# A change to a kernel

A Trainium2 kernel in raw Bass for eight cores. Each change is traced through the code before it is run; then its result is given, and at the end why.

## The inputs

From the reference program:

~~~python
D_MODEL = 1024
BATCH = 1
SEQ = 1024
DEPTH = 1
HEAD_DIM = D_MODEL // 16
ATTN_HEADS = 8
ATTN_KV_HEADS = 2
ATTN_GROUP = ATTN_HEADS // ATTN_KV_HEADS
ATTN_WIDTH = ATTN_HEADS * HEAD_DIM
KV_WIDTH = ATTN_KV_HEADS * HEAD_DIM
WINDOW = 128
BLOCK = 128
ROPE_THETA = 10000.0
POOL_WINDOWS = (2, 4, 8, 16)
POOL_GROUPS = 4
POOL_WIDTH = D_MODEL - ATTN_WIDTH
POOL_CH = POOL_WIDTH // POOL_GROUPS
MIX_WIDTH = ATTN_WIDTH + POOL_WIDTH
IN_WIDTH = ATTN_WIDTH + 2 * KV_WIDTH + POOL_WIDTH
PEER_HEADS = 8
PEER_N_KEYS = 128
PEER_N_EXPERTS = PEER_N_KEYS * PEER_N_KEYS
PEER_TOPK = 16
PEER_QDIM = 256
PEER_HALF = PEER_QDIM // 2
PEER_CHUNK = 128
DEEPNORM_ALPHA = (2.0 * DEPTH) ** 0.25
DEEPNORM_BETA = (8.0 * DEPTH) ** -0.25
LN_EPS = 1e-5
kernel_name = "hybrid_swa_sink_pool_peer_deepnorm_adaln"
_drawn_inputs = setup_inputs
def setup_inputs(seed: int = 0) -> dict:
    key = jax.random.key(seed)
    ks = jax.random.split(key, 20)
    def nrm(k, shape, s):
        return jax.random.normal(k, shape, jnp.float32) * s
    col_scale = jnp.concatenate([
        jnp.ones((ATTN_WIDTH + KV_WIDTH,), jnp.float32),
        jnp.full((KV_WIDTH + POOL_WIDTH,), DEEPNORM_BETA, jnp.float32)])
    return {
        "x": nrm(ks[0], (BATCH, SEQ, D_MODEL), 1.0),
        "c": nrm(ks[1], (BATCH, D_MODEL), 1.0),
        "w_ada": nrm(ks[2], (DEPTH, D_MODEL, 6 * D_MODEL), 0.1 * D_MODEL ** -0.5),
        "b_ada": nrm(ks[3], (DEPTH, 6 * D_MODEL), 0.02),
        "w_in": nrm(ks[4], (DEPTH, D_MODEL, IN_WIDTH), D_MODEL ** -0.5) * col_scale,
        "attn_sinks": nrm(ks[5], (DEPTH, ATTN_HEADS), 1.0),
        "w_pool": nrm(ks[6], (DEPTH, POOL_GROUPS, POOL_CH, POOL_CH), POOL_CH ** -0.5),
        "pool_scale": 1.0 + nrm(ks[7], (DEPTH, POOL_WIDTH), 0.02),
        "w_out": nrm(ks[8], (DEPTH, MIX_WIDTH, D_MODEL), DEEPNORM_BETA * MIX_WIDTH ** -0.5),
        "ln1_g": 1.0 + nrm(ks[9], (DEPTH, D_MODEL), 0.02),
        "ln1_b": nrm(ks[10], (DEPTH, D_MODEL), 0.02),
        "w_pq": nrm(ks[11], (DEPTH, D_MODEL, PEER_HEADS * PEER_QDIM), D_MODEL ** -0.5),
        "peer_k1": nrm(ks[12], (DEPTH, PEER_N_KEYS, PEER_HALF), PEER_HALF ** -0.5),
        "peer_k2": nrm(ks[13], (DEPTH, PEER_N_KEYS, PEER_HALF), PEER_HALF ** -0.5),
        "peer_u": nrm(ks[14], (DEPTH, PEER_N_EXPERTS, D_MODEL), D_MODEL ** -0.5),
        "peer_v": nrm(ks[15], (DEPTH, PEER_N_EXPERTS, D_MODEL), DEEPNORM_BETA),
        "ln2_g": 1.0 + nrm(ks[16], (DEPTH, D_MODEL), 0.02),
        "ln2_b": nrm(ks[17], (DEPTH, D_MODEL), 0.02),
    }
def setup_inputs(seed=0):
    import zlib
    import numpy as np
    out = dict(_drawn_inputs(seed))
    spreads = {}
    factors = {'attn_sinks': 8.0, 'pool_scale': 3.447, 'ln2_g': 2.86, 'ln2_b': 2.874}
    for name, (base, spread) in spreads.items():
        noise = np.random.default_rng([zlib.crc32(name.encode()), seed]).standard_normal(out[name].shape)
        drawn = base * np.exp(spread * noise) if base else spread * noise
        out[name] = __import__('jax').numpy.asarray(drawn.astype(out[name].dtype))
    for name, factor in factors.items():
        out[name] = (out[name] * factor).astype(out[name].dtype)
    return out
~~~

## The kernel

This version passes the check below. Parts that the changes do not touch are left out, as marked.

~~~python
from contextlib import ExitStack
import concourse.bass as bass
from concourse import mybir
ALU = mybir.AluOpType
ACT = mybir.ActivationFunctionType
AX = mybir.AxisListType
F32 = mybir.dt.float32
U32 = mybir.dt.uint32
CORES = 8
P = 128
D = 1024
DC = D // P
NB = 512
HD = 64
HALF = HD // 2
HEADS, KV_HEADS = 8, 2
QW, KVW = HEADS * HD, KV_HEADS * HD
ROTATED = HEADS + KV_HEADS
POOLS = (2, 4, 8, 16)
PG = len(POOLS)
PW = D - QW
QKV_W = QW + 2 * KVW
IN_W = QKV_W + PW
PEER_HEADS, KEYS, TOPK = 8, 128, 16
HALF_Q = 128
STEPS = PEER_HEADS * TOPK
FIRST = 2
ALPHA = 2.0 ** 0.25
EPS = 1e-5
NEG = -1e30
LOWEST = -3.0e38
RECTS = ((0, 2, 16), (2, 5, 5), (5, 8, 2), (8, 16, 1))
CAND = sum((a1 - a0) * w for a0, a1, w in RECTS)
SHIFT1, SCALE1, GATE1, SHIFT2, SCALE2, GATE2 = range(6)
KIND_ORDER = (SCALE1, SHIFT1, GATE1, SCALE2, SHIFT2, GATE2)
PIECE_J = 2
PIECES = DC // PIECE_J
ROWS = ("ln1_g", "ln1_b", "ln2_g", "ln2_b", GATE1, SCALE2, SHIFT2, GATE2)
ROW = {name: n for n, name in enumerate(ROWS)}
C_IDENT = 0
C_COUNT = C_IDENT + P
C_WIDTH = C_COUNT + CAND
M_MASK = 0
M_BAND = M_MASK + 2 * P
M_COS = M_BAND + PG * 2 * P
M_SIN = M_COS + 2 * HALF
M_WIDTH = M_SIN + 2 * HALF
PREV, OWN = 0, 1
OUT_PARTS = (slice(0, 5 * P), slice(5 * P, D))
SLOT = 2 * D
TILE = P // 2
PAIRED = 120
FOLD_AT = PAIRED + 4
HOT = 16
PER_SLOT = 2
HOT_SLOTS = HOT // PER_SLOT
RING = 15
NORM_AT = 105
UP, PICK, DOWN, MOD = "up", "pick", "down", "modulation"
UP_AFTER = (7, 7, 13, 19, 23, 29, 33, 39)
DOWN_AFTER = tuple(k | 1 for k in range(103, 103 + 2 * HOT_SLOTS, 2))
EARLY_MODS = 2
MOD_AFTER = (65, 71)
GATE_AT = MOD_AFTER[-1] + 3
EARLY_ROUTES, SECOND_ROUTE = 2, 3
ROUTE_AFTER = dict(zip(range(EARLY_ROUTES, PEER_HEADS), (8, 16, 24, 32, 40, 48)))
SOFT_AFTER = {21: (2, 3), 37: (4, 5), 52: (6, 7)}
SHARE_AFTER = {23: (2, 3), 39: (4, 5), 54: (6, 7)}
HALVES_AFTER, TURN_AT, SPREAD_FROM = 54, 55, 57
PAIRS_BY_QUERY = {7: 4}
PICKS_BY_QUERY = 2 * sum(PAIRS_BY_QUERY.values())
SOFT_BY_QUERY = {3: 0}
GELU_AT = UP_AFTER[-1] + 3
ORDERS = (0, 24)
MIXED_FROM = 2
H2_AT = (17,)
INDEX_AT = {11: (2, 3, 0), 19: (3, 2, 1), 27: (4, 3, 2), 35: (5, 2, 3), 43: (6, 2, 3), 51: (7, 2, 3)}
GATES_AT = {25: (2, 3, 2), 41: (4, 2, 3), 55: (6, 3, 4)}
BATCH, GROUP = 4, 32
BATCHES, GROUPS, PER_GROUP = P // BATCH, P // GROUP, GROUP // BATCH
ROW_BUFS = 4
WEIGHT_LAG = 3
COLD = float(KEYS * KEYS)
def ring_order():
    order = [(UP, n) for n, k in enumerate(UP_AFTER) if k < 0]
    for k in range(STEPS):
        order.append((PICK, k))
        order += [(UP, n) for n, after in enumerate(UP_AFTER) if after == k]
        order += [(DOWN, n) for n, after in enumerate(DOWN_AFTER) if after == k]
        order += [(MOD, n) for n, after in enumerate(MOD_AFTER) if after == k]
    return order
ORDER = ring_order()
TURN = {event: n for n, event in enumerate(ORDER)}
def spread_after(b):
    return SPREAD_FROM + 1 * b // 1
def order_of(k):
    return (k // 2 + 1) % len(ORDERS) if k >= MIXED_FROM * TOPK else 0
def arrived(turn):
    return 16 * sum({PICK: 1, MOD: 0}.get(ORDER[n][0], PER_SLOT) for n in range(turn % RING, turn + 1, RING))
def on_vector(kind, n):
    return kind in (SCALE1, SHIFT1, GATE1, SCALE2) or (kind == SHIFT2 and n < PIECES - 1)
def pieces_used(kind, n):
    order = [(k, m) for k in KIND_ORDER for m in range(PIECES) if on_vector(k, m) == on_vector(kind, n)]
    return order.index((kind, n)) + 1
def of_block(tensor, a):
    return tensor.rearrange("p (x a y) -> p x a y", a=4, y=8)[:, :, a, :]
def of_order(tensor, n):
    return tensor.rearrange("p (b f) -> p b f", f=2 * len(ORDERS))[:, :, 2 * (n - 1):2 * n]
def of_mixed(tensor):
    return tensor.rearrange("p (b f) -> p b f", f=2 * len(ORDERS))[:, :, 0:2 * (len(ORDERS) - 1)]
class Chain:
    def __init__(self, eng, sem):
        self.eng, self.sem, self.n = eng, sem, 0
    def step(self, ins):
        ins.then_inc(self.sem, 1)
        self.n += 1
    def wait(self):
        self.eng.wait_ge(self.sem, self.n)
    def link(self, ins):
        self.step(ins)
        self.wait()
def build(nc, d):
    with ExitStack() as ctx:
        sb = lambda n, s, t=F32: ctx.enter_context(nc.sbuf_tensor(n, s, t))
        sem = lambda n: ctx.enter_context(nc.semaphore(n))
        spare = sb("spare", [P, SLOT])
        early, win = sb("early", [P, 4 * SLOT]), sb("w_in_then_mix_then_wpq", [P, 5 * SLOT])
        wout, wada = sb("w_out_then_wpq", [P, 4 * SLOT]), sb("w_ada_pieces", [P, PIECES, PIECE_J, D])
        hT = early[:, 0:2048].rearrange("p (j t) -> p j t", j=DC)
        acc_a, acc_b, acc_c, acc_d = early[:, 2048:3072], early[:, 3072:4096], early[:, 6144:7168], early[:, 7168:8192]
        ln1 = early[:, 4096:6144].rearrange("p (a n) -> p a n", a=2)
        fold = early[:, 6144:8192].rearrange("p (a n) -> p a n", a=2)
        w_qkv, w_pin = (win[:, a:b].rearrange("p (j n) -> p j n", j=DC) for a, b in ((0, DC * QKV_W), (DC * QKV_W, DC * IN_W)))
        w_out = wout[:, :].rearrange("p (j n) -> p j n", j=DC)
        in_slot = [win[:, n * SLOT:(n + 1) * SLOT] for n in range(5)]
        out_slot = [wout[:, n * SLOT:(n + 1) * SLOT] for n in range(4)]
        ada_slot = [wada[:, n, :, :].rearrange("p j n -> p (j n)") for n in range(PIECES)]
        wpq = [s.rearrange("p (j n) -> p j n", j=DC) for s in (*ada_slot[0:3], *in_slot)]
        slots = [ada_slot[3], early[:, 3 * SLOT:4 * SLOT], spare[:, :], *ada_slot[0:3], in_slot[0], out_slot[0], *out_slot[2:4], out_slot[1], *in_slot[1:5]]
        hot_w = early[:, 0:HOT * P].rearrange("p (c t) -> p c t", c=HOT)
        uT = early[:, HOT * P:HOT * P + 2 * D].rearrange("p (b j e) -> p b j e", b=2, j=DC)
        one_col = early[:, HOT * P:HOT * P + 2 * GROUP * HOT].rearrange("p (b t c) -> p b t c", b=2, t=GROUP)
        ln2 = early[:, HOT * P:HOT * P + 2 * D].rearrange("p (a n) -> p a n", a=2)
        one_row = early[:, HOT * P + 2 * GROUP * HOT:HOT * P + 2 * GROUP * HOT + ROW_BUFS * BATCH * P].rearrange("p (b t e) -> p b t e", b=ROW_BUFS, t=BATCH)
        h2_last = early[:, 3 * SLOT - D:3 * SLOT]
        at = [0]
        def mix_buffer(width):
            at[0] += width
            return win[:, at[0] - width:at[0]]
        s_all = mix_buffer(HEADS * 2 * P).rearrange("p (h k) -> p h k", h=HEADS)
        rot_a, rot_b, qk = (mix_buffer((ROTATED + KV_HEADS) * HD) for _ in range(3))
        qT = mix_buffer(QW).rearrange("p (j t) -> p j t", t=P)
        kT = mix_buffer(2 * P).rearrange("p (b t) -> p b t", b=2)
        pin = mix_buffer(2 * PW).rearrange("p (b n) -> p b n", b=2)
        at[0] = DC * QKV_W
        pT = mix_buffer(HEADS * 2 * P).rearrange("p (n t) -> p n t", t=P)
        mixT = mix_buffer(D).rearrange("p (j t) -> p j t", j=DC)
        pooledT = mix_buffer(PW)
        v = sb("v", [P, 2, KVW])
        const, mix_const = sb("const", [P, C_WIDTH]), sb("mix_const", [P, M_WIDTH])
        ident, count = const[:, C_IDENT:C_IDENT + P], const[:, C_COUNT:C_COUNT + CAND]
        c_col, c_act, c_rep = sb("c_col", [P, DC]), sb("c_act", [P, DC]), sb("c_rep", [P, DC, P])
        b_col, mod_col = sb("b_col", [P, 2, DC]), sb("mod_col", [P, 2, DC])
        rows, pick_row, ones = sb("rows", [len(ROWS), D]), sb("pick_row", [len(ROWS), len(ROWS), P]), sb("ones", [P, P])
        gate = sb("gate", [P, D])
        x, z, h2 = sb("x", [P, D]), sb("z", [P, D]), sb("h2", [P, D])
        h2T, keysT = sb("h2T", [P, DC, P]), sb("keysT", [P, 2, KEYS])
        sink, small, w_pool, pool_col = sb("sink", [P, HEADS]), sb("small", [P, 5, HEADS]), sb("w_pool", [P, PG, P]), sb("pool_col", [P, PG])
        stats, mv, rstd, power = sb("stats", [P, 2, 2, 6]), sb("mean_var", [P, 2, 2]), sb("rstd", [P, 2, 2]), sb("power", [P, 1])
        peer_qT, score = sb("peer_qT", [P, 2, 2, P]), sb("score", [P, PEER_HEADS, 2, KEYS])
        vals, keys_u, keys_f = sb("vals", [P, 2, TOPK]), sb("keys_u", [P, 2, TOPK], U32), sb("keys_f", [P, 2, TOPK])
        rest, cand, cand_rest, cand_e = sb("rest", [P, 2, KEYS]), sb("cand", [P, CAND]), sb("cand_rest", [P, CAND]), sb("cand_e", [P, CAND])
        top, pos_u, pos_f = sb("top", [P, TOPK]), sb("pos_u", [P, TOPK], U32), sb("pos_f", [P, TOPK])
        picked = z[:, 0:TOPK * CAND].rearrange("p (k n) -> p k n", k=TOPK)
        expert_f, expert_u = sb("expert_f", [P, PEER_HEADS, TOPK]), sb("expert_u", [P, STEPS], U32)
        last_u = sb("last_u", [P, 2], U32)
        soft, soft_sum, gates = sb("soft", [P, PEER_HEADS, TOPK]), sb("soft_sum", [P, PEER_HEADS, 2]), sb("gates", [P, STEPS])
        hid, act_u, weight, diag = sb("hid", [P, STEPS]), sb("act_u", [P, STEPS]), sb("weight", [P, STEPS]), sb("diag", [P, 4, P])
        tile_diag = diag[:, :, :].rearrange("p b (c t) -> p (b c) t", c=2)
        iota_row, iota_col = sb("iota_row", [P, P]), sb("iota_col", [P, 1])
        hot_key, hot_row, hot_used = sb("hot_key", [P, HOT]), sb("hot_row", [P, HOT]), sb("hot_used", [P, HOT])
        up_u, down_u, key_rank = sb("up_u", [P, HOT], U32), sb("down_u", [P, HOT], U32), sb("key_rank", [P, 4])
        hot_flag = sb("hot_flag", [P, TOPK])
        turn_keys, square, key_of_rank, before = (z[:, n * P:(n + 1) * P] for n in range(4))
        junk = z[:, 4 * P:5 * P]
        is_hot = mix_const[:, 0:TOPK * HOT].rearrange("p (k c) -> p k c", k=TOPK)
        shares = mix_const[:, 512:640]
        by_pick = mix_const[:, 640:1024].rearrange("p (a t) -> p a t", a=3)
        half_u, half_f = sb("half_u", [P, 2, P], U32), mix_const[:, 1024:1280].rearrange("p (a k) -> p a k", a=2)
        ident_tile, paired = sb("ident_tile", [P, TILE]), score[:, :, :, :].rearrange("p h a k -> p (h a k)")
        mixed_f = mix_const[:, 256:384].rearrange("p (h k) -> p h k", h=PEER_HEADS)
        mixed_gates, mixed_expert_u = mix_const[:, 384:512], sb("mixed_expert_u", [P, PEER_HEADS - MIXED_FROM, TOPK], U32)
        ident_orders = (ident, w_pool[:, 0, :])
        tile_orders = (ident_tile[:, :], w_pool[:, 1, 0:TILE])
        h2_orders = (h2[:, :], h2_last)
        ps = ctx.enter_context(nc.psum_tensor("ps", [P, 8 * NB], F32))
        bank = lambda b, n=1: ps[:, b * NB:(b + n) * NB]
        c_in, head_in, b_in, xT_in, mix_in = sem("c_in"), sem("head_in"), sem("b_in"), sem("xT_in"), sem("mix_in")
        keys_in, w_out_in, out_stored = sem("keys_in"), sem("w_out_in"), sem("out_stored")
        w_qkv_in, w_pin_in = [sem(f"w_qkv_in{n}") for n in range(PIECES)], sem("w_pin_in")
        ada_in = [sem(f"ada_in{n}") for n in range(PIECES)]
        wpq_in = [sem(f"wpq_in{h}") for h in range(PEER_HEADS)]
        last_v_in = sem("last_v_in")
        uv_in = [sem(f"uv_in{n}") for n in range(RING)]
        ada_by_dve, ada_by_pe = sem("ada_by_dve"), sem("ada_by_pe")
        init_zero, init_in = sem("init_zero"), sem("init_in")
        set_up, silu_done, rep_ready = sem("set_up"), sem("silu_done"), sem("rep_ready")
        row_done, row_copied = sem("row_done"), sem("row_copied")
        col_done, x_turned, x_ready, hT_ready = sem("col_done"), sem("x_turned"), sem("x_ready"), sem("hT_ready")
        proj_done, pool_in_done, pin_ready, v_ready = sem("proj_done"), sem("pool_in_done"), sem("pin_ready"), sem("v_ready")
        rope_read, rope_done = sem("rope_read"), sem("rope_done")
        pooled_done, pooledT_ready, qk_turned, qkT_ready = sem("pooled_done"), sem("pooledT_ready"), sem("qk_turned"), sem("qkT_ready")
        scores_done, s_ready, negm_ready, exp_done = sem("scores_done"), sem("s_ready"), sem("negm_ready"), sem("exp_done")
        rden_ready, probs_ready, pT_done, pT_ready = sem("rden_ready"), sem("probs_ready"), sem("pT_done"), sem("pT_ready")
        y_done, mixb_ready, pv_done, mixa_ready = sem("y_done"), sem("mixb_ready"), sem("pv_done"), sem("mixa_ready")
        gate_done, gate_ready, scale2_done, shift2_done = sem("gate_done"), sem("gate_ready"), sem("scale2_done"), sem("shift2_done")
        out_done, var_ready, rstd_ready, h2_ready = sem("out_done"), sem("var_ready"), sem("rstd_ready"), sem("h2_ready")
# ... lines 218 to 220 left out
        hid_ready, gelu_done, weight_ready, diag_ready = sem("hid_ready"), sem("gelu_done"), sem("weight_ready"), sem("diag_ready")
# ... lines 222 to 229 left out
        slot_free, out_ready = sem("slot_free"), sem("out_ready")
# ... lines 231 to 238 left out
        def _(sp):
            def load_kind(kind, first=0, end=PIECES):
                for n in range(first, end):
                    if kind != KIND_ORDER[0]:
                        before = KIND_ORDER[KIND_ORDER.index(kind) - 1]
                        sp.wait_ge(ada_by_dve if on_vector(before, n) else ada_by_pe, pieces_used(before, n))
                    sp.dma_start(wada[:, n, :, :], d["w_ada"][kind, n]).then_inc(ada_in[n], 16)
            sp.dma_start(c_col[:, :], d["c"]).then_inc(c_in, 16)
# ... lines 247 to 271 left out
                sp.dma_start(out_slot[n].rearrange("p (j n) -> p j n", j=PIECE_J), d["w_ada"][GATE2, n]).then_inc(gate2_in[n], 16)
            for n in range(len(MOD_AFTER)):
                turn, piece = TURN[MOD, n], EARLY_MODS + n
                sp.wait_ge(slot_free, turn - RING + 1)
                sp.dma_start(slots[turn % RING].rearrange("p (j n) -> p j n", j=PIECE_J), d["w_ada"][GATE2, piece]).then_inc(gate2_in[piece], 16)
            for n, cols in enumerate(OUT_PARTS):
                sp.wait_ge(out_ready, n + 1)
                sp.dma_start(d["out"][:, cols], z[:, cols]).then_inc(out_stored, 16)
            sp.wait_ge(out_stored, 16 * len(OUT_PARTS))
        @block.gpsimd
        def _(pool):
            nc.gpsimd.memset(ones[:, :], 1.0).then_inc(set_up, 1)
            nc.gpsimd.memset(power[:, :], -0.5).then_inc(set_up, 1)
            nc.gpsimd.memset(spare[:, :], 0.0).then_inc(spare_clear, 1)
            for n, (init, kind) in enumerate(((acc_c, GATE1), (acc_d, SCALE2), (h2[:, :], SHIFT2))):
                nc.gpsimd.memset(init, 0.0).then_inc(init_zero, 1)
                pool.wait_ge(init_zero, n + 1)
                pool.dma_start(init[0:1, :], d["rows"][ROW[kind]:ROW[kind] + 1, :]).then_inc(init_in, 16)
            pool.wait_ge(head_in, 32)
            nc.gpsimd.tensor_copy(pick_row[:, :, :], const[0:len(ROWS), 0:len(ROWS)].unsqueeze(2).to_broadcast([len(ROWS), len(ROWS), P])).then_inc(rep_ready, 1)
            pool.wait_ge(silu_done, 1)
            nc.gpsimd.tensor_copy(c_rep[:, :, :], c_act[:, :].unsqueeze(2).to_broadcast([P, DC, P])).then_inc(rep_ready, 1)
            pool.wait_ge(set_up, 2)
            def root(n):
                pool.wait_ge(var_ready, n + 1)
                nc.gpsimd.tensor_tensor(rstd[:, n, 0:1], rstd[:, n, 1:2], power[:, :], ALU.pow).then_inc(rstd_ready, 1)
            by_half = d["uv"].rearrange("e (a n) -> (e a) n", a=2)
            def slot_of(turn):
                if turn == 0:
                    pool.wait_ge(ada_by_pe, pieces_used(SHIFT2, PIECES - 1))
                elif turn == 1:
                    pool.wait_ge(x1_ready, 1)
                elif turn == 2:
                    pool.wait_ge(spare_clear, 1)
                elif turn < 7:
                    pool.wait_ge(q_done, turn - 2)
                elif turn in (7, 10):
                    pool.wait_ge(gate_part, 1 + turn // 10)
                elif turn in (8, 9):
                    pool.wait_ge(out_done, 1)
                elif turn < RING:
                    pool.wait_ge(q_done, turn - 6)
                else:
                    pool.wait_ge(slot_free, turn - RING + 1)
                return turn % RING
            def gather_hot(turn, n, index):
                slot = slot_of(turn)
                for c in range(PER_SLOT):
                    pool.indirect_dma_start(slots[slot][:, c * D:(c + 1) * D], None, by_half,
                                            bass.IndirectOffsetOnAxis(ap=index[:, n * PER_SLOT + c:n * PER_SLOT + c + 1], axis=0),
                                            bounds_check=2 * KEYS * KEYS - 1, oob_is_err=False).then_inc(uv_in[slot], 16)
            def gather_pick(turn, k):
                h = k // TOPK
                if h >= MIXED_FROM and k % TOPK == 0:
                    pool.wait_ge(index_moved, h - MIXED_FROM + 1)
                    nc.gpsimd.tensor_copy(of_mixed(mixed_expert_u[:, h - MIXED_FROM, :]), of_mixed(mixed_f[:, h, :])).then_inc(index_ready, 1)
                    pool.wait_ge(index_ready, h - MIXED_FROM + 1)
                if k % TOPK in (0, FIRST):
                    pool.wait_ge(route_ready, 2 * h + (1 if k % TOPK == 0 and h < MIXED_FROM else 2))
                slot = slot_of(turn)
                if k == STEPS - 1:
                    for part, landed in ((0, uv_in[slot]), (1, last_v_in)):
                        pool.indirect_dma_start(slots[slot][:, part * D:(part + 1) * D], None, by_half,
                                                bass.IndirectOffsetOnAxis(ap=last_u[:, part:part + 1], axis=0),
                                                bounds_check=2 * KEYS * KEYS - 1, oob_is_err=False).then_inc(landed, 16)
                else:
                    index = mixed_expert_u[:, h - MIXED_FROM, k % TOPK:k % TOPK + 1] if order_of(k) else expert_u[:, k:k + 1]
                    pool.indirect_dma_start(slots[slot], None, d["uv"], bass.IndirectOffsetOnAxis(ap=index, axis=0),
                                            bounds_check=KEYS * KEYS - 1, oob_is_err=False).then_inc(uv_in[slot], 16)
            pool.wait_ge(up_ready, 1)
            gather_hot(TURN[UP, 0], 0, up_u)
            gather_hot(TURN[UP, 1], 1, up_u)
            root(0)
            for turn, (what, n) in enumerate(ORDER):
                if what == UP and n < 2:
                    continue
                if what == PICK:
                    gather_pick(turn, n)
                elif what == UP:
                    gather_hot(turn, n, up_u)
                elif what == DOWN:
                    if n == 0:
                        pool.wait_ge(down_ready, 1)
                    gather_hot(turn, n, down_u)
            root(1)
        @block.scalar
        def _(act):
            copy = lambda dst, src, scale=1.0: nc.scalar.activation(dst, src, ACT.Copy, scale=scale)
            act.dma_start(const[:, :], d["const"]).then_inc(head_in, 16)
            act.dma_start(rows[:, :], d["rows"]).then_inc(head_in, 16)
            act.wait_ge(c_in, 16)
            nc.scalar.activation(c_act[:, :], c_col[:, :], ACT.Silu).then_inc(silu_done, 1)
            def norm_row(n):
                act.wait_ge(row_done, n + 1)
                copy(ln1[:, n, :], bank(4 + 2 * n, 2)).then_inc(row_copied, 1)
            for n in range(2):
                norm_row(n)
            act.wait_ge(x_turned, 1)
            copy(x[:, :], bank(6, 2)).then_inc(x_ready, 1)
            act.wait_ge(rope_read, 1)
            copy(v[:, OWN, :], bank(1)[:, KVW:2 * KVW])
            copy(v[:, PREV, :], bank(3)[:, KVW:2 * KVW]).then_inc(v_ready, 1)
            act.wait_ge(qk_turned, 1)
            copy(qT[:, :, :], bank(5).rearrange("p (j t) -> p j t", t=P))
            copy(kT[:, :, :], bank(3)[:, 0:2 * P].rearrange("p (b t) -> p b t", t=P)).then_inc(qkT_ready, 1)
            act.wait_ge(pool_in_done, 1)
            copy(pin[:, OWN, :], bank(2)).then_inc(pin_ready, 1)
            for r in range(2):
                act.wait_ge(negm_ready, r + 1)
                for hd in range(4 * r, 4 * r + 4):
                    nc.scalar.activation(s_all[:, hd, :], s_all[:, hd, :], ACT.Exp, bias=small[:, 1, hd:hd + 1], accum_out=small[:, 2, hd:hd + 1])
                nc.scalar.activation(small[:, 3, 4 * r:4 * r + 4], small[:, 3, 4 * r:4 * r + 4], ACT.Exp).then_inc(exp_done, 1)
            for r in range(2):
                act.wait_ge(exp_done, r + 1)
                act.wait_ge(rden_ready, r + 1)
                for hd in range(4 * r, 4 * r + 4):
                    last = copy(s_all[:, hd, :], s_all[:, hd, :], small[:, 4, hd:hd + 1])
                last.then_inc(probs_ready, 1)
                if r == 0:
                    act.wait_ge(pool_in_done, 2)
                    copy(pin[:, PREV, :], bank(4)).then_inc(pin_ready, 1)
            for n in range(4):
                if n == 2:
                    act.wait_ge(pooled_done, 1)
                    copy(pooledT[:, :], bank(4)).then_inc(pooledT_ready, 1)
                act.wait_ge(pT_done, n + 1)
                copy(pT[:, 4 * n:4 * n + 4, :], bank(2 + n % 2).rearrange("p (j t) -> p j t", t=P)).then_inc(pT_ready, 1)
            act.wait_ge(pv_done, 1)
            copy(mixT[:, 0:4, :], bank(4).rearrange("p (j t) -> p j t", t=P)).then_inc(mixa_ready, 1)
            act.wait_ge(gate_done, 1)
            copy(gate[:, :], bank(6, 2)).then_inc(gate_ready, 1)
            act.wait_ge(y_done, 1)
            act.wait_ge(tile_ready, 1)
            def set_order(dst, src):
                for a in range(4):
                    last = copy(of_block(dst, a), of_block(src, 3 - a))
                last.then_inc(order_ready, 1)
            set_order(ident_orders[1], ident)
            set_order(tile_orders[1], ident_tile[:, :])
            act.wait_ge(order_ready, 2)
            for n in range(2):
                act.wait_ge(h2_turned, n + 1)
                copy(h2T[:, 4 * n:4 * n + 4, :], bank(4 + n).rearrange("p (j t) -> p j t", t=P)).then_inc(h2T_ready, 1)
            def copy_query(h):
                act.wait_ge(q_done, h + 1)
                if h >= 2:
                    act.wait_ge(key_scores_done, h - 1)
                copy(peer_qT[:, h % 2, :, :], bank(2 + h % 2)[:, 0:2 * P].rearrange("p (a t) -> p a t", a=2)).then_inc(qT_ready, 1)
            def copy_score(h):
                act.wait_ge(key_scores_done, h + 1)
                copy(score[:, h, :, :], bank(h % 2)[:, 0:2 * KEYS].rearrange("p (a k) -> p a k", a=2)).then_inc(score_ready, 1)
            def softmax(h):
                act.wait_ge(top_ready, h + 1)
                nc.scalar.activation(soft[:, h, :], soft[:, h, :], ACT.Exp, accum_out=soft_sum[:, h, 0:1]).then_inc(soft_done, 1)
            def weights(k):
                act.wait_ge(hid_ready, k + 1)
                nc.scalar.activation(act_u[:, k:k + 1], hid[:, k:k + 1], ACT.Gelu).then_inc(gelu_done, 1)
                act.wait_ge(gelu_done, k + 1)
                if k % TOPK == 0:
                    act.wait_ge(gates_ready, k // TOPK + 1)
                    if k >= MIXED_FROM * TOPK:
                        act.wait_ge(gates_moved, k // TOPK // 2)
                gate_k = (mixed_gates if order_of(k) else gates)[:, k:k + 1]
                copy(weight[:, k:k + 1], act_u[:, k:k + 1], gate_k).then_inc(weight_ready, 1)
                act.wait_ge(weight_ready, k + 1)
                behind = 8 if k < PAIRED else 4
                if k >= behind:
                    act.wait_ge(slot_free, TURN[PICK, k - behind] + 1)
                if k < PAIRED:
                    copy(tile_diag[:, k % 8, :], tile_orders[order_of(k)], weight[:, k:k + 1]).then_inc(diag_ready, 1)
                else:
                    copy(diag[:, k % 4, :], ident_orders[order_of(k)], weight[:, k:k + 1]).then_inc(diag_ready, 1)
            def move_h2(n):
                act.wait_ge(h2_turn_done, n + 1)
                copy(h2_orders[n + 1], bank(0, 2)).then_inc(h2_moved, 1)
            def move_index(h, b, _):
                act.wait_ge(index_turned, h - MIXED_FROM + 1)
                copy(of_mixed(mixed_f[:, h, :]), of_mixed(bank(b)[:, 0:TOPK])).then_inc(index_moved, 1)
            def move_gates(h, b, _):
                act.wait_ge(gates_turned, h // 2)
                copy(of_mixed(mixed_gates[:, h * TOPK:(h + 2) * TOPK]), of_mixed(bank(b)[:, 2 * TOPK:4 * TOPK])).then_inc(gates_moved, 1)
            def turned_rows(c):
                act.wait_ge(u_turned, c + 1)
                if c >= 2:
                    act.wait_ge(hot_hid_done, c - 1)
                copy(uT[:, c % 2, :, :], bank(0, 2).rearrange("p (j e) -> p j e", j=DC)).then_inc(uT_ready, 1)
            def late_norm_row(n):
                act.wait_ge(row_done, 3 + n)
                copy(ln2[:, n, :], bank(0, 2)).then_inc(late_row_copied, 1)
            def hot_gelu(g):
                act.wait_ge(hot_hid_done, 4 * g + 4)
                nc.scalar.activation(hot_w[:, 4 * g:4 * g + 4, :], bank(2 + g % 2).rearrange("p (c t) -> p c t", c=4), ACT.Gelu).then_inc(hot_gelu_done, 1)
            copy_query(0)
            copy_score(0)
            picks = 0
            for h in range(1, PEER_HEADS):
                copy_query(h)
                if h > 1:
                    copy_score(h - 1)
                if h in SOFT_BY_QUERY:
                    softmax(SOFT_BY_QUERY[h])
                for _ in range(2 * PAIRS_BY_QUERY.get(h, 0)):
                    if picks == 0:
                        act.wait_ge(tile_ready, 1)
                    weights(picks)
                    if picks == SECOND_ROUTE:
                        softmax(1)
                    picks += 1
            copy_score(PEER_HEADS - 1)
            act.wait_ge(x1_ready, 1)
            for what, n in ORDER:
                if what == UP:
                    for c in range(n * PER_SLOT, (n + 1) * PER_SLOT):
                        turned_rows(c)
                        if c % 4 == 0 and c > 0:
                            hot_gelu(c // 4 - 1)
                elif what == PICK:
                    if n >= PICKS_BY_QUERY:
                        weights(n)
                    if n - 2 in H2_AT:
                        move_h2(H2_AT.index(n - 2))
                    if n - 2 in GATES_AT:
                        move_gates(*GATES_AT[n - 2])
                    if n - 2 in INDEX_AT:
                        move_index(*INDEX_AT[n - 2])
                    if n == GELU_AT:
                        hot_gelu(HOT // 4 - 1)
                    for h in SOFT_AFTER.get(n, ()):
                        softmax(h)
                    if n == GATE_AT:
                        act.wait_ge(gate_done, 2)
                        copy(gate[:, :], bank(0, 2)).then_inc(gate_ready, 1)
                    for m in range(2):
                        if n == NORM_AT + 4 * m + 1:
                            late_norm_row(m)
                    if n == PAIRED + 1:
                        act.wait_ge(slot_free, TURN[PICK, PAIRED - 1] + 1)
                        for half in range(2):
                            copy(paired[:, half * D:(half + 1) * D], bank(4 + 2 * half, 2)).then_inc(paired_copied, 1)
        @block.tensor
        def _(pe):
            mm = nc.tensor.matmul
            def bias_row(b, half, row, start):
                return mm(bank(b + half), pick_row[:, row, :], rows[:, half * NB:(half + 1) * NB], start=start, stop=True)
            def add_piece(b, kind, n, start, stop):
                pe.wait_ge(ada_in[n], 16 * (KIND_ORDER.index(kind) + 1))
                for j in range(PIECE_J):
                    for half in range(2):
                        last = mm(bank(b + half), c_rep[:, n * PIECE_J + j, :], wada[:, n, j, half * NB:(half + 1) * NB],
                                  start=(start and j == 0), stop=(stop and j == PIECE_J - 1))
                last.then_inc(ada_by_pe, 1)
            def summed_rows(b, kind, acc, pieces=PIECES):
                pe.wait_ge(ada_by_dve, pieces_used(kind, pieces - 1))
                for half in range(2):
                    last = mm(bank(b + half), ones[:, :], acc[:, half * NB:(half + 1) * NB], start=(pieces == PIECES), stop=True)
                return last
            pe.wait_ge(set_up, 2)
            pe.wait_ge(rep_ready, 2)
            def norm_row(n):
                for half in range(2):
                    last = bias_row(4 + 2 * n if n < 2 else 0, half, n, True)
                last.then_inc(row_done, 1)
            for n in range(2):
                norm_row(n)
            for n, (kind, acc) in enumerate(((SCALE1, acc_a), (SHIFT1, acc_b))):
                pe.wait_ge(ada_by_dve, pieces_used(kind, PIECES - 1))
                for j in range(DC):
                    last = mm(bank(3 - n)[:, j:j + 1], acc[:, j * P:(j + 1) * P], ones[:, 0:1], start=True, stop=True)
                last.then_inc(col_done, 1)
            pe.wait_ge(row_copied, 2)
            pe.wait_ge(xT_in, 16)
            for j in range(DC):
                last = nc.tensor.transpose(bank(6, 2)[:, j * P:(j + 1) * P], hT[:, j, OWN * P:(OWN + 1) * P], ident)
            last.then_inc(x_turned, 1)
            def project(j0, j1, w, *parts):
                for j in range(j0, j1):
                    for b, block_of, src, width in parts:
                        last = mm(bank(b)[:, 0:width], hT[:, j, block_of * P:(block_of + 1) * P], w[:, j, src:src + width],
                                  start=(j == 0), stop=(j == DC - 1))
                return last
            for j in range(DC):
                if j % PIECE_J == 0:
                    pe.wait_ge(w_qkv_in[j // PIECE_J], 16)
                pe.wait_ge(hT_ready, j + 1)
                last = project(j, j + 1, w_qkv, (0, OWN, 0, QW), (1, OWN, QW, 2 * KVW), (3, PREV, QW, 2 * KVW))
            last.then_inc(proj_done, 1)
            pe.wait_ge(w_pin_in, 16)
            project(0, DC - 2, w_pin, (2, OWN, 0, PW))
            pe.wait_ge(rope_done, 1)
            pe.wait_ge(v_ready, 1)
            for j in range(4):
                nc.tensor.transpose(bank(5)[:, j * P:(j + 1) * P], qk[:, j * P:(j + 1) * P], ident)
            nc.tensor.transpose(bank(3)[:, 0:P], qk[:, QW + KVW:QW + 2 * KVW], ident)
            nc.tensor.transpose(bank(3)[:, P:2 * P], qk[:, QW:QW + KVW], ident).then_inc(qk_turned, 1)
            project(DC - 2, DC, w_pin, (2, OWN, 0, PW)).then_inc(pool_in_done, 1)
            pe.wait_ge(qkT_ready, 1)
            for r in range(2):
                if r == 1:
                    pe.wait_ge(pin_ready, 1)
                for n in range(4):
                    last = mm(bank(2 * r, 2)[:, n * 2 * P:(n + 1) * 2 * P], qT[HD * r:HD * r + HD, n, :], kT[HD * r:HD * r + HD, :, :], start=True, stop=True)
                last.then_inc(scores_done, 1)
            project(0, DC, w_pin, (4, PREV, 0, PW)).then_inc(pool_in_done, 1)
            def turn_probs(n):
                pe.wait_ge(probs_ready, n // 2 + 1)
                if n >= 2:
                    pe.wait_ge(pT_ready, n - 1)
                for i in range(4):
                    hd, b = 2 * n + i // 2, i % 2
                    last = nc.tensor.transpose(bank(2 + n % 2)[:, i * P:(i + 1) * P], s_all[:, hd, b * P:(b + 1) * P], ident)
                last.then_inc(pT_done, 1)
            pe.wait_ge(s_ready, 2)
            turn_probs(0)
            turn_probs(1)
            pe.wait_ge(pin_ready, 2)
            for g in range(PG):
                for b in (OWN, PREV):
                    band = M_BAND + (2 * g + b) * P
                    last = mm(bank(4)[:, g * P:(g + 1) * P], pin[:, b, g * P:(g + 1) * P], mix_const[:, band:band + P], start=(b == OWN), stop=(b == PREV))
            last.then_inc(pooled_done, 1)
            turn_probs(2)
            turn_probs(3)
            pe.wait_ge(pooledT_ready, 1)
            for g in range(PG):
                last = mm(bank(5)[:, g * P:(g + 1) * P], w_pool[:, g, :], pooledT[:, g * P:(g + 1) * P], start=True, stop=True)
            last.then_inc(y_done, 1)
            def project_out(js, start):
                for j in js:
                    for half in range(2):
                        last = mm(bank(half), mixT[:, j, :], w_out[:, j, half * NB:(half + 1) * NB], start=(start and j == js[0]), stop=(not start and j == js[-1]))
                return last
# ... lines 603 to 630 left out
            def queries(h):
                e = h % 2
                pe.wait_ge(wpq_in[h], 16)
                if h == 0:
                    pe.wait_ge(h2T_ready, 2)
                if h >= 2:
                    pe.wait_ge(qT_ready, h - 1)
                for a in range(2):
                    for j in range(DC):
                        last = mm(bank(2 + e)[:, a * P:(a + 1) * P], wpq[h][:, j, a * HALF_Q:(a + 1) * HALF_Q], h2T[:, j, :],
                                  start=(j == 0), stop=(j == DC - 1))
                last.then_inc(q_done, 1)
            def key_scores(h):
                e = h % 2
                pe.wait_ge(qT_ready, h + 1)
                if h >= 2:
                    pe.wait_ge(score_ready, h - 1)
                for a in range(2):
                    last = mm(bank(e)[:, a * KEYS:(a + 1) * KEYS], peer_qT[:, e, a, :], keysT[:, a, :], start=True, stop=True)
                last.then_inc(key_scores_done, 1)
            def add_half(k, half):
                slot = slots[TURN[PICK, k] % RING]
                return mm(bank(2 + half), diag[:, k % 4, :], slot[:, D + half * NB:D + (half + 1) * NB], start=False, stop=(k == STEPS - 1))
            def add_expert(k):
                pe.wait_ge(diag_ready, k + 1)
                add_half(k, 0)
                add_half(k, 1).then_inc(slot_free, 1)
            def add_pair(k):
                pe.wait_ge(diag_ready, k + 2)
                for half in range(2):
                    for c in range(2):
                        slot, cols = slots[TURN[PICK, k + c] % RING], slice(c * TILE, (c + 1) * TILE)
                        for r in range(2):
                            rows_r = slice(r * TILE, (r + 1) * TILE)
                            last = mm(bank(4 + 2 * r + half)[cols, :], tile_diag[rows_r, (k + c) % 8, :], slot[rows_r, D + half * NB:D + (half + 1) * NB],
                                      start=(k == 0), stop=(k == PAIRED - 2))
                        if half == 1:
                            last.then_inc(slot_free, 1)
            def fold_pairs():
                pe.wait_ge(paired_copied, 2)
                for half in range(2):
                    for r in range(2):
                        mm(bank(2 + half)[r * TILE:(r + 1) * TILE, :], ident_tile[:, :], paired[:, r * D + half * NB:r * D + (half + 1) * NB], start=False, stop=False)
            def turn_h2(m, k):
                pe.wait_ge(order_ready, 2)
                pe.wait_ge(uT_ready, PER_SLOT * sum(after < k for after in UP_AFTER))
                if m >= 1:
                    pe.wait_ge(h2_moved, m)
                for half in range(2):
                    cols = slice(half * NB, (half + 1) * NB)
                    last = mm(bank(half), ident_orders[m + 1], h2[:, cols], start=True, stop=True)
                last.then_inc(h2_turn_done, 1)
            def small_bank_free(k):
                pe.wait_ge(index_moved, sum(at < k for at in INDEX_AT))
                pe.wait_ge(gates_moved, sum(at < k for at in GATES_AT))
            def turn_index(k, h, b, gelus):
                pe.wait_ge(order_ready, 2)
                pe.wait_ge(route_ready, 2 * (h + 1))
                if gelus:
                    pe.wait_ge(hot_gelu_done, gelus)
                small_bank_free(k)
                if k in GATES_AT:
                    pe.wait_ge(gates_moved, sum(at <= k for at in GATES_AT))
                for n in range(1, len(ORDERS)):
                    last = mm(of_order(bank(b)[:, 0:TOPK], n), ident_orders[n], of_order(expert_f[:, h, :], n), start=True, stop=True)
                last.then_inc(index_turned, 1)
            def turn_gates(k, h, b, gelus):
                pe.wait_ge(gates_ready, h + 2)
                pe.wait_ge(hot_gelu_done, gelus)
                small_bank_free(k)
                for n in range(1, len(ORDERS)):
                    last = mm(of_order(bank(b)[:, 2 * TOPK:4 * TOPK], n), ident_orders[n], of_order(gates[:, h * TOPK:(h + 2) * TOPK], n), start=True, stop=True)
                last.then_inc(gates_turned, 1)
            def turn_rows(c):
# ... lines 705 to 709 left out
                if c == 0:
                    pe.wait_ge(score_ready, PEER_HEADS)
                else:
                    pe.wait_ge(uT_ready, c)
                u = slots[turn % RING][:, (c % PER_SLOT) * D:(c % PER_SLOT + 1) * D]
# ... lines 715 to 717 left out
            def hot_hidden(c):
                pe.wait_ge(uT_ready, c + 1)
                if c % 4 == 0:
                    small_bank_free(UP_AFTER[min(c + 1, HOT - 1) // PER_SLOT] + 1)
                if c >= 8 and c % 4 == 0:
                    pe.wait_ge(hot_gelu_done, c // 4 - 1)
                for j in range(DC):
                    last = mm(bank(2 + c // 4 % 2)[:, (c % 4) * P:(c % 4 + 1) * P], uT[:, c % 2, j, :], h2T[:, j, :], start=(j == 0), stop=(j == DC - 1))
                    if c % PER_SLOT == 0 and j == 0:
                        last.then_inc(slot_free, 1)
                last.then_inc(hot_hid_done, 1)
            def turn_by_pick():
                pe.wait_ge(uT_ready, HOT)
                pe.wait_ge(h2_moved, len(H2_AT))
                pe.wait_ge(halves_ready, 1)
                for a, src in enumerate((half_f[:, 0, :], half_f[:, 1, :], shares)):
                    last = nc.tensor.transpose(bank(0)[:, a * P:(a + 1) * P], src, ident)
                last.then_inc(by_pick_turned, 1)
            def spread(b):
                g = b * BATCH // GROUP
                pe.wait_ge(row_ones_ready, b + 1)
                if b == 0:
                    pe.wait_ge(hot_gelu_done, HOT // 4)
                    small_bank_free(STEPS)
                if b % PER_GROUP == 0 and g >= 2:
                    pe.wait_ge(hot_w_ready, g - 1)
                for t in range(b * BATCH, (b + 1) * BATCH):
                    last = mm(bank(2 + g % 2)[:, (t % GROUP) * HOT:(t % GROUP + 1) * HOT], one_row[:, b % ROW_BUFS, t % BATCH, :], one_col[:, g % 2, t % GROUP, :],
                              start=True, stop=True)
                last.then_inc(spread_done, 1)
            def add_hot(n):
                turn = TURN[DOWN, n]
                if n == 0:
                    pe.wait_ge(hot_w_ready, GROUPS)
                pe.wait_ge(uv_in[turn % RING], arrived(turn))
                for c in range(n * PER_SLOT, (n + 1) * PER_SLOT):
                    v_rows = slots[turn % RING][:, (c % PER_SLOT) * D:(c % PER_SLOT + 1) * D]
                    for half in range(2):
                        last = mm(bank(2 + half), hot_w[:, c, :], v_rows[:, half * NB:(half + 1) * NB], start=(c == 0), stop=False)
                last.then_inc(slot_free, 1)
# ... lines 758 to 787 left out
            for what, n in ORDER[:-2]:
# ... lines 789 to 797 left out
                elif what == MOD:
                    add_modulation(n)
                elif PICKS_BY_QUERY <= n < PAIRED and n % 2 == 1:
                    if n in H2_AT:
                        turn_h2(H2_AT.index(n), n)
# ... lines 803 to 815 left out
                    if n == NORM_AT + 4:
                        pe.wait_ge(late_row_copied, 1)
                        norm_row(3)
                elif n >= PAIRED:
                    add_expert(n)
                    if n == FOLD_AT:
# ... lines 822 to 830 left out
        def _(dve):
            V = nc.vector
# ... lines 833 to 844 left out
            def sum_chunks(kind, acc, j0=0, j1=DC, init=None):
                for j in range(j0, j1):
# ... lines 847 to 853 left out
                    elif j == 0:
                        last = V.tensor_scalar(acc, chunk, c_j, None, ALU.mult)
                    else:
                        if in_piece:
                            chain.wait()
                        else:
                            dve.wait_ge(ada_by_dve, pieces_used(kind, n - 1))
                        last = V.scalar_tensor_tensor(acc, chunk, c_j, acc, ALU.mult, ALU.add)
                    if in_piece == PIECE_J - 1:
                        last.then_inc(ada_by_dve, 1)
                    else:
                        chain.step(last)
            sum_chunks(SCALE1, acc_a)
# ... lines 867 to 892 left out
            def scores_and_max(r):
                hs = slice(4 * r, 4 * r + 4)
                dve.wait_ge(scores_done, r + 1)
                V.scalar_tensor_tensor(s_all[:, hs, :], bank(2 * r, 2).rearrange("p (n k) -> p n k", n=4), HD ** -0.5,
                                       mix_const[:, M_MASK:M_MASK + 2 * P].unsqueeze(1).to_broadcast([P, 4, 2 * P]), ALU.mult, ALU.add).then_inc(s_ready, 1)
                dve.wait_ge(s_ready, r + 1)
                chain.link(V.tensor_reduce(small[:, 0, hs], s_all[:, hs, :], AX.X, ALU.max))
                chain.link(V.tensor_tensor(small[:, 0, hs], small[:, 0, hs], sink[:, hs], ALU.max))
                V.tensor_tensor(small[:, 3, hs], sink[:, hs], small[:, 0, hs], ALU.subtract)
                V.tensor_scalar(small[:, 1, hs], small[:, 0, hs], -1.0, None, ALU.mult).then_inc(negm_ready, 1)
            def denominators(r):
                hs = slice(4 * r, 4 * r + 4)
                dve.wait_ge(exp_done, r + 1)
                chain.link(V.tensor_tensor(small[:, 0, hs], small[:, 2, hs], small[:, 3, hs], ALU.add))
                V.reciprocal(small[:, 4, hs], small[:, 0, hs]).then_inc(rden_ready, 1)
# ... lines 908 to 934 left out
            def norm_root(n):
                chain.wait()
                chain.link(V.bn_aggr(mv[:, n, :], stats[:, n, :, :]))
                V.tensor_scalar_add(rstd[:, n, 1:2], mv[:, n, 1:2], EPS).then_inc(var_ready, 1)
            def centred(dst, n, gain):
                return V.scalar_tensor_tensor(dst, z[:, :], mv[:, n, 0:1], gain, ALU.subtract, ALU.mult)
# ... lines 941 to 1014 left out
            def share(h):
                dve.wait_ge(soft_done, h + 1)
                ks = slice(h * TOPK, (h + 1) * TOPK)
                chain.link(V.reciprocal(soft_sum[:, h, 1:2], soft_sum[:, h, 0:1]))
                chain.link(V.tensor_scalar(shares[:, ks], soft[:, h, :], soft_sum[:, h, 1:2], None, ALU.mult))
                V.scalar_tensor_tensor(gates[:, ks], expert_f[:, h, :], COLD, shares[:, ks], ALU.is_lt, ALU.mult).then_inc(gates_ready, 1)
            def hidden(k):
                turn = TURN[PICK, k]
                dve.wait_ge(uv_in[turn % RING], arrived(turn))
                u = slots[turn % RING][:, 0:D]
                if k == MIXED_FROM * TOPK:
                    dve.wait_ge(h2_moved, len(H2_AT))
                V.scalar_tensor_tensor(u, u, 1.0, h2_orders[order_of(k)], ALU.mult, ALU.mult, accum_out=hid[:, k:k + 1]).then_inc(hid_ready, 1)
            def halves():
                dve.wait_ge(route_ready, 2 * PEER_HEADS)
                V.tensor_scalar(half_u[:, 0, :], expert_u[:, :], 7, KEYS - 1, ALU.logical_shift_right, ALU.bitwise_and)
                chain.link(V.tensor_scalar(half_u[:, 1, :], expert_u[:, :], KEYS - 1, None, ALU.bitwise_and))
                V.tensor_copy(half_f[:, :, :], half_u[:, :, :]).then_inc(halves_ready, 1)
            def take_by_pick():
                dve.wait_ge(by_pick_turned, 1)
                dve.wait_ge(hot_hid_done, HOT)
                V.tensor_copy(by_pick[:, :, :], bank(0)[:, 0:3 * P].rearrange("p (a t) -> p a t", a=3)).then_inc(by_pick_taken, 1)
                dve.wait_ge(by_pick_taken, 1)
            def row_ones(b):
                if b >= ROW_BUFS:
                    dve.wait_ge(spread_done, b - ROW_BUFS + 1)
                shape, ts = [P, BATCH, P], slice(b * BATCH, (b + 1) * BATCH)
                V.tensor_tensor(one_row[:, b % ROW_BUFS, :, :], by_pick[:, 0, ts].unsqueeze(2).to_broadcast(shape), iota_row[:, :].unsqueeze(1).to_broadcast(shape),
                                ALU.is_equal).then_inc(row_ones_ready, 1)
            def col_ones(g):
                if g >= 2:
                    dve.wait_ge(spread_done, (g - 1) * PER_GROUP)
                shape, ts = [P, GROUP, HOT], slice(g * GROUP, (g + 1) * GROUP)
                chain.link(V.tensor_tensor(one_col[:, g % 2, :, :], by_pick[:, 1, ts].unsqueeze(2).to_broadcast(shape), hot_key[:, :].unsqueeze(1).to_broadcast(shape),
                                           ALU.is_equal))
                chain.step(V.tensor_tensor(one_col[:, g % 2, :, :], one_col[:, g % 2, :, :], by_pick[:, 2, ts].unsqueeze(2).to_broadcast(shape), ALU.mult))
            def hot_weight(g):
                if g == 0:
                    dve.wait_ge(hot_gelu_done, HOT // 4)
                dve.wait_ge(spread_done, (g + 1) * PER_GROUP)
                w = hot_w[:, :, g * GROUP:(g + 1) * GROUP].rearrange("p c t -> p t c")
                V.tensor_tensor(w, w, bank(2 + g % 2)[:, 0:GROUP * HOT].rearrange("p (t c) -> p t c", t=GROUP), ALU.mult).then_inc(hot_w_ready, 1)
            def rows_to_load():
                dve.wait_ge(hot_w_ready, GROUPS)
                chain.link(V.tensor_reduce(hot_used[:, :], hot_w[:, :, :], AX.X, ALU.max, apply_absolute_value=True))
                chain.link(V.tensor_scalar(hot_used[:, :], hot_used[:, :], 0.0, 2 * COLD, ALU.is_equal, ALU.mult))
                V.tensor_tensor(down_u[:, :], hot_used[:, :], hot_row[:, :], ALU.add).then_inc(down_ready, 1)
            def route(h):
                route_keys(h)
                route_picks(h)
# ... lines 1065 to 1067 left out
            for n in range(EARLY_MODS):
                dve.wait_ge(gate2_in[n], 16)
                for j in range(PIECE_J):
                    chunk, c_j = out_slot[n][:, j * D:(j + 1) * D], c_act[:, n * PIECE_J + j:n * PIECE_J + j + 1]
                    if n == 0 and j == 0:
                        last = V.tensor_scalar(gate[:, :], chunk, c_j, None, ALU.mult)
                    else:
                        if j:
                            chain.wait()
                        else:
                            dve.wait_ge(gate_part, n)
                        last = V.scalar_tensor_tensor(gate[:, :], chunk, c_j, gate[:, :], ALU.mult, ALU.add)
                    if j == PIECE_J - 1:
                        last.then_inc(gate_part, 1)
                    else:
                        chain.step(last)
            dve.wait_ge(h2_ready, 1)
# ... lines 1085 to 1125 left out
def shape_constants(core):
# ... lines 1127 to 1135 left out
    for g, w in enumerate(POOLS):
        tokens = np.minimum(t + 1, w) if core == 0 else w
        own = np.where((s <= t) & (t - s < w), 1.0 / tokens, 0.0) - (s == t)
        prev = np.where((t + P - s < w) & (core > 0), 1.0 / w, 0.0)
# ... lines 1140 to 1149 left out
def kernel(x, c, w_ada, b_ada, w_in, attn_sinks, w_pool, pool_scale, w_out, ln1_g, ln1_b,
# ... lines 1151 to 1154 left out
    def by_chunk(w):
        return np.ascontiguousarray(w.reshape(DC, P, -1).transpose(1, 0, 2))
    def by_piece(w, pieces):
        return np.ascontiguousarray(w.reshape(pieces, DC // pieces, P, -1).transpose(0, 2, 1, 3))
    b_kind = b_ada[0].reshape(6, D)
    ln = {"ln1_g": ln1_g[0], "ln1_b": ln1_b[0], "ln2_g": ln2_g[0], "ln2_b": ln2_b[0]}
    shared = {
        "c": np.ascontiguousarray(c[0].reshape(DC, P).T),
        "w_ada": np.ascontiguousarray(w_ada[0].reshape(PIECES, PIECE_J, P, 6, D).transpose(3, 0, 2, 1, 4)),
        "b_col": np.ascontiguousarray(np.stack([b_kind[SCALE1], b_kind[SHIFT1]]).reshape(2, DC, P).transpose(2, 0, 1)),
        "rows": np.stack([ln[name] if name in ln else b_kind[name] for name in ROWS]),
        "w_qkv": by_piece(w_in[0][:, 0:QKV_W], PIECES),
        "w_pin": by_chunk(np.ascontiguousarray(w_in[0][:, QKV_W:])),
# ... lines 1168 to 1177 left out
    for core in range(CORES):
# ... lines 1179 to 1181 left out
    d = {n: nc.dram_tensor(f"in_{n}_dram", a.shape, mybir.dt.from_np(a.dtype), kind="ExternalInput").ap() for n, a in maps[0].items()}
    d["out"] = nc.dram_tensor("out_dram", (P, D), F32, kind="ExternalOutput").ap()
# ... lines 1184 to 1187 left out
~~~

## The check

Each version is built for the chip and then run in the instruction-level simulator with its race detector on. The run must end, and the outputs must be finite and agree with the reference within bounds. A version can fail by a data race, a semaphore race, a deadlock, NaN or inf, wrong values, a read of memory that it has not written, or a refusal by the build. The simulator fills memory that was never written with NaN and refuses most reads of bytes that still belong to an earlier tile.

## Change 1, to the kernel above

~~~diff
--- before.py
+++ after.py
@@ -49,7 +49,7 @@
 OUT_PARTS = (slice(0, 5 * P), slice(5 * P, D))
 SLOT = 2 * D
 TILE = P // 2
-PAIRED = 120
+PAIRED = 116
 FOLD_AT = PAIRED + 4
 HOT = 16
 PER_SLOT = 2
~~~

### Trace

1. The only hunk changes `PAIRED` from 120 to 116.
   - `FOLD_AT = PAIRED + 4` becomes 120.
   - `weights` switches its branch and its `behind` at k = 116; the copies into `paired` move to pick 117.
   - `add_pair`'s stop becomes k = 114; the PE loop calls `add_expert` from 116.
   - Touched: `diag`/`tile_diag`, `score` as `paired`, banks 2 to 7, `slot_free`, `diag_ready`, `paired_copied`.

2. Event order. `DOWN_AFTER` is 103, 105, ..., 117, independent of `PAIRED`. Turn of pick k = 8 ups + 2 mods + k + earlier downs. Pick 112 has downs after 103..111 in front (5): turn 127. Pick 113: 128. Pick 114 has 6 downs: 130. Pick 115: 131. Pick 116 has 7: 133. Pick 117: 134. Each turn yields one `slot_free` increment, so the numbering still works.

3. PE branch. `PICKS_BY_QUERY <= n < PAIRED and n % 2 == 1` last holds at n = 115, so the last pair is (114, 115) and `stop=(k == PAIRED - 2)` holds at 114. From 116 `add_expert` adds into banks 2 and 3, which `add_hot(0)` opened with `start=(c == 0)` after pick 103. Nothing is dropped or added twice. 116 is even, so no pair is split.

4. Evacuation of banks 4 to 7. The scalar queue, at n = 117, waits for `TURN[PICK, 115] + 1` = 132 and copies into `paired`. The last pair is complete at that count. `fold_pairs` at pick 120 waits for `paired_copied` 2. That handover closes.

5. Buffers of the diagonals. `tile_diag` is `diag` seen as eight 64-column tiles, so `diag[:, i, :]` holds the bytes of tiles 2i and 2i+1. Pick k < 116 writes tile k % 8; pick k >= 116 writes tiles 2(k % 4) and 2(k % 4) + 1. Is each tile's last reader awaited by `act.wait_ge(slot_free, TURN[PICK, k - behind] + 1)`?

6. Old switch, for comparison: k = 120 writes tiles 0, 1, last used by picks 112, 113, and waited for pick 116. k = 121 writes tiles 2, 3, used by 114, 115, and waited for 117. k = 122 writes tiles 4, 5, used by 116, 117, and waited for 118. k = 123 writes tiles 6, 7 (118, 119) and waited for 119. All covered.

7. New switch, k = 116: 116 % 4 = 0, so tiles 0 and 1 are overwritten; their readers are picks 112 (112 % 8 = 0) and 113. The wait is `slot_free >= 128`, pick 112's increment. In `add_pair(112)` that increment is on the c = 0 matmul of half 1; the two c = 1 matmuls of half 1, reading tile 1, are issued after it. They are not covered.

8. k = 117: 117 % 4 = 1, so tiles 2 and 3 are overwritten; readers are picks 114 and 115, both in `add_pair(114)`. The wait is for pick 113, `slot_free >= 129`. The pair's own increments bring the count to 131 and 132. The whole pair 114 may still be unread when `copy(diag[:, k % 4, :], ...)` runs.

9. Could another wait order these? `weights(117)` waits for `hid_ready` 118, `gelu_done` and `weight_ready`; the last two come from the same engine. `hidden(117)` waits for its gather, and `slot_of(134)` waits for `slot_free >= 120`, below 132. The wait for 132 in the `PAIRED + 1` branch follows `weights(n)` in the code, so it comes too late. The gates wait needs k % 16 == 0. `add_pair(114)` needs only `diag_ready` 116, which forces nothing after its reads. Vector code around the picks is partly left out, but the printed `hidden` has no wait on these turns.

10. k = 118 and 119: tiles 4 to 7, last used by 108 to 111; the waits for picks 114 and 115 cover them. From 120 each `diag` slot waits for its own previous user, k - 4. Only 116 and 117 are exposed.

11. Ordering across engines: the Trainium skill's architecture overview states that engines run in parallel and synchronize only through semaphores, so no queue order links the scalar write to the TensorE reads.

12. Weighing: the forecast is a data race in SBUF on `diag`, scalar writes at picks 116 and 117 against PE reads of pairs 112 and 114. The missing order holds on every schedule, so the detector should report it ahead of any wrong value. Accumulation groups and the fold appear intact.

Verdict before the run: it fails with a data race (chance of passing: 5 in 100).

### Result

The version failed with a data race.

~~~text
RaceCondition: Single-core race (core 0)
WRITE(diag) without proper synchronization with prior op READ(diag) which is PE instruction #1195, but this WRITE is only synchronized with PE instructions through #1194.
Prior Instruction I-3423 :  PE Matmult out=[dt.float32@ps_set+264704:[[4096, 64], [1, 512]]] in=[dt.float32@w_out_then_wpq_set+5632:[[8192, 64], [1, 512]], dt.float32@diag_set+64:[[512, 64], [1, 64]]] start_tensor_calc=False stop_tensor_calc=False tile_size=(64, 64) tile_position=(0, 64) 
Current Instruction I-1847 : ACT Activation wait:S[slot_free]>=128 out=[dt.float32@diag_set:[[512, 128], [1, 128]]] in=[dt.float32@w_pool_set:[[512, 128], [1, 128]], 0, dt.float32@weight_set+116:[[128, 128], [1, 1]], 0] func=ActivationFunctionType.Copy  update:S[diag_ready]++1
~~~

## Trying a fix

Step 7 found it: `weight_set+116` is pick 116, READ #1195 is pair 112's first c = 1 matmul of half 1 (tile 1, `diag_set+64`), and `slot_free>=128` ends at #1194. Step 8's pick 117 needs mending too. The waits must name picks 113 and 115, leaving the `diag` layout alone.

~~~diff
--- before.py
+++ after.py
@@ -435,5 +435,5 @@
                 copy(weight[:, k:k + 1], act_u[:, k:k + 1], gate_k).then_inc(weight_ready, 1)
                 act.wait_ge(weight_ready, k + 1)
-                behind = 8 if k < PAIRED else 4
+                behind = 8 if k < PAIRED else {PAIRED: 3, PAIRED + 1: 2}.get(k, 4)
                 if k >= behind:
                     act.wait_ge(slot_free, TURN[PICK, k - behind] + 1)
~~~

Pick 116 now waits for `slot_free` 129 and pick 117 for 132, each count carried by the last matmul of its pair. Deadlock is the new risk, but pair 114 needs only `diag_ready` 116, already given, and the scalar queue waited for 132 just afterwards anyway. Picks 118 and 119 stay covered. A second fault in lines left out remains possible, though the fold and the accumulation groups recount cleanly. Chance of passing: 92 in 100.

The patched version passed the check.

The run confirms that counts 129 and 132 give the detector the order it lacked, with no deadlock or wrong value behind it; the patched version was not run on a chip. The patch cures the fault with no surplus order at these two writes. It gives up the overlap of those copies with pairs 112 and 114. Rotating the `k % 4` index in both `weights` and `add_half` would be another place; no run tested that.

## Why change 1 failed

A write to reused bytes has to wait for their last reader. The Trainium skill's TensorE page says matmuls start and complete in program order, so a count carried by the second pick's last matmul covers its whole pair. With `PAIRED = 120`, a multiple of 8, the two tilings lined up and a lag of 4 reached past both old readers. A chip could be harmed too, by a tile of `diag` overwritten before its read (not run).

The trace in hindsight. The forecast was right. Steps 5 to 7 decided it and hold: two tiles per `diag` slot, and a wait that ends inside `add_pair(112)`.

Step 2's one `slot_free` per turn leans on `add_modulation`, whose body is not printed, and step 3 on a PE loop that is partly left out; the wait in the message bears out the turn of pick 112.

The message does not name the second exposure, pick 117 over pair 114 in step 8. It rests on the printed lines, and the patched version closes it together with the first, so no run tested it alone. Step 9's partly unseen Vector code gave no other order for pick 116.

To carry over. When a constant moves the point where one buffer changes from small tiles to larger slots, recompute for each first write after the switch which earlier reads used those bytes, and check that its wait, or another order made before it, reaches the last of them, including the second half of a pair.
